# Ordering of gate stores against the gated residual adds on VectorE, and the step count ScalarE waits for before taking the RMS root

A Trainium2 kernel in raw Bass, reviewed for correctness before it was run.

## The reference

~~~python
import jax, jax.numpy as jnp
from jax import lax
import numpy as np
D_MODEL = 2048
BATCH = 1
SEQ = 256
DEPTH = 2
N_MIXERS = 2
N_HEADS = 16
HEAD_DIM = D_MODEL // N_HEADS
Q_BLOCK = 128
CONV_WIDTH = 3
D_FF = 4 * D_MODEL
N_MOD = 6
RMS_EPS = 1e-6
FORGET_BIAS_CENTER = 3.0
kernel_name = 'fox_shortconv_hybrid_adaln'
def rmsnorm(x, gain):
    xf = x.astype(jnp.float32)
    inv = lax.rsqrt(jnp.mean(xf * xf, axis=-1, keepdims=True) + RMS_EPS)
    return (xf * inv).astype(x.dtype) * gain
def modulate(h, shift, scale):
    return h * (1.0 + scale[:, None, :]) + shift[:, None, :]
def fox_attention(q, k, v, log_f):
    B, H, S, Dh = q.shape
    nb = S // Q_BLOCK
    F = jnp.cumsum(log_f.astype(jnp.float32), axis=-1)
    q_blocks = q.reshape(B, H, nb, Q_BLOCK, Dh).transpose(2, 0, 1, 3, 4)
    F_blocks = F.reshape(B, H, nb, Q_BLOCK).transpose(2, 0, 1, 3)
    k_pos = jnp.arange(S)
    scale = HEAD_DIM ** -0.5
    def one_block(args):
        blk, q_i, F_i = args
        s = jnp.einsum('bhqd,bhkd->bhqk', q_i, k).astype(jnp.float32) * scale
        s = s + F_i[..., :, None] - F[..., None, :]
        q_pos = blk * Q_BLOCK + jnp.arange(Q_BLOCK)
        causal = k_pos[None, :] <= q_pos[:, None]
        s = jnp.where(causal, s, -jnp.inf)
        p = jax.nn.softmax(s, axis=-1)
        return jnp.einsum('bhqk,bhkd->bhqd', p.astype(v.dtype), v)
    out = lax.map(one_block, (jnp.arange(nb), q_blocks, F_blocks))
    return out.transpose(1, 2, 0, 3, 4).reshape(B, H, S, Dh)
def fox_mixer(h, w_in, b_f, w_out):
    B, S, D = h.shape
    proj = h @ w_in
    q, k, v, f_logit = jnp.split(proj, [D, 2 * D, 3 * D], axis=-1)
    to_heads = lambda t: t.reshape(B, S, N_HEADS, HEAD_DIM).transpose(0, 2, 1, 3)
    log_f = jax.nn.log_sigmoid((f_logit + b_f).astype(jnp.float32)).transpose(0, 2, 1)
    o = fox_attention(to_heads(q), to_heads(k), to_heads(v), log_f)
    o = o.transpose(0, 2, 1, 3).reshape(B, S, D)
    return o @ w_out
def short_conv_mixer(h, w_in, conv_w, w_out):
    S = h.shape[1]
    proj = h @ w_in
    b_gate, c_gate, u = jnp.split(proj, 3, axis=-1)
    u = c_gate * u
    u_pad = jnp.pad(u, ((0, 0), (CONV_WIDTH - 1, 0), (0, 0)))
    y = sum(conv_w[tap] * u_pad[:, tap:tap + S, :] for tap in range(CONV_WIDTH))
    return (b_gate * y) @ w_out
def sq_relu_mlp(h, w_up, w_down):
    return jnp.square(jax.nn.relu(h @ w_up)) @ w_down
def setup_inputs(seed: int = 0) -> dict:
    key = jax.random.key(seed)
    ks = jax.random.split(key, 16)
    D = D_MODEL
    n_fox = (DEPTH + 1) // 2
    n_conv = DEPTH // 2
    nrm = lambda k, shape, fan_in, mult=1.0: jax.random.normal(k, shape, jnp.float32) * (mult * fan_in ** -0.5)
    return {
        'x': jax.random.normal(ks[0], (BATCH, SEQ, D), jnp.float32),
        'c': jax.random.normal(ks[1], (BATCH, D), jnp.float32),
        'ada_w': nrm(ks[2], (DEPTH, D, N_MOD * D), D, 0.5),
        'ada_b': 0.01 * jax.random.normal(ks[3], (DEPTH, N_MOD * D), jnp.float32),
        'norm_mix': 1.0 + 0.02 * jax.random.normal(ks[4], (DEPTH, D), jnp.float32),
        'norm_mlp': 1.0 + 0.02 * jax.random.normal(ks[5], (DEPTH, D), jnp.float32),
        'fox_w_in': nrm(ks[6], (n_fox, D, 3 * D + N_HEADS), D),
        'fox_b_f': FORGET_BIAS_CENTER + 0.1 * jax.random.normal(ks[7], (n_fox, N_HEADS), jnp.float32),
        'fox_w_out': nrm(ks[8], (n_fox, D, D), D),
        'conv_w_in': nrm(ks[9], (n_conv, D, 3 * D), D),
        'conv_w': nrm(ks[10], (n_conv, CONV_WIDTH, D), CONV_WIDTH),
        'conv_w_out': nrm(ks[11], (n_conv, D, D), D),
        'mlp_w_up': nrm(ks[12], (DEPTH, D, D_FF), D),
        'mlp_w_down': nrm(ks[13], (DEPTH, D_FF, D), D_FF),
        'final_norm': 1.0 + 0.02 * jax.random.normal(ks[14], (D,), jnp.float32),
    }
def reference(x, c, ada_w, ada_b, norm_mix, norm_mlp, fox_w_in, fox_b_f, fox_w_out,
              conv_w_in, conv_w, conv_w_out, mlp_w_up, mlp_w_down, final_norm):
    c_act = jax.nn.silu(c)
    for i in range(DEPTH):
        mod = c_act @ ada_w[i] + ada_b[i]
        sh_mix, sc_mix, g_mix, sh_mlp, sc_mlp, g_mlp = jnp.split(mod, N_MOD, axis=-1)
        h = modulate(rmsnorm(x, norm_mix[i]), sh_mix, sc_mix)
        j = i // N_MIXERS
        if i % N_MIXERS == 0:
            mix = fox_mixer(h, fox_w_in[j], fox_b_f[j], fox_w_out[j])
        else:
            mix = short_conv_mixer(h, conv_w_in[j], conv_w[j], conv_w_out[j])
        x = x + g_mix[:, None, :] * mix
        h = modulate(rmsnorm(x, norm_mlp[i]), sh_mlp, sc_mlp)
        x = x + g_mlp[:, None, :] * sq_relu_mlp(h, mlp_w_up[i], mlp_w_down[i])
    return rmsnorm(x, final_norm)
_drawn_inputs = setup_inputs
def setup_inputs(seed=0):
    import zlib
    import numpy as np
    out = dict(_drawn_inputs(seed))
    spreads = {}
    factors = {'norm_mix': 4.547, 'norm_mlp': 4.27, 'fox_b_f': 64.0, 'final_norm': 7.657}
    for name, (base, spread) in spreads.items():
        noise = np.random.default_rng([zlib.crc32(name.encode()), seed]).standard_normal(out[name].shape)
        drawn = base * np.exp(spread * noise) if base else spread * noise
        out[name] = __import__('jax').numpy.asarray(drawn.astype(out[name].dtype))
    for name, factor in factors.items():
        out[name] = (out[name] * factor).astype(out[name].dtype)
    return out
~~~

## The kernel before

This version failed with a data race:

~~~text
RaceCondition: Single-core race (core 0)
READ(gate) without proper synchronization with prior op WRITE(gate) which is DVE instruction #461, but this READ is only synchronized with DVE instructions through #459.
Prior Instruction I-19182 : DVE TensorTensor wait:S[gate_arrived]>=16 out=[dt.float32@gate_set:[[2048, 128], [1, 512]]] in=[dt.float32@ps_set+3584:[[4096, 128], [1, 512]], dt.float32@gate_set:[[2048, 128], [1, 512]]] op=AluOpType.add  update:S[mod_ready]++1
Current Instruction I-19187 : DVE TensorTensor wait:S[split_used]>=104 out=[dt.float32@scratch_set:[[2048, 128], [1, 1024]]] in=[dt.float32@ps_set:[[4096, 128], [1, 1024]], dt.float32@gate_set:[[2048, 128], [0, 2], [1, 512]]] op=AluOpType.mult  update:S[evacuated0]++1
~~~

Parts that the change does not touch are left out, as marked.

~~~python
from contextlib import ExitStack
import concourse.bass as bass
from concourse import mybir
F32 = mybir.dt.float32
F32R = mybir.dt.float32r
ACT = mybir.ActivationFunctionType
ALU = mybir.AluOpType
AX = mybir.AxisListType
P = 128
D = 2048
T = 256
H = 16
DH = D // H
FF = 4 * D
NMOD = 6
EPS = 1e-6
SCALE = float(DH) ** -0.5
MASKED = -1.0e30
KC = D // P
TT = T // P
NU = 512
NB = NU // P
NG = D // NU
QK = 4
NQ = KC // QK
EK = 2
NE = KC // EK
WR = 4
SLICES = FF // D
VROWS = 96
U_QKV = 0
U_OUT0 = U_QKV + 3 * NG
U_MLP0 = U_OUT0 + NG
U_CONV = U_MLP0 + 2 * NG * SLICES
# ... lines 35 to 37 left out
PARTS = [(0, 0), (0, 1), (0, 2), (0, 3), (0, 4), (0, 5), (1, 0), (1, 1), (1, 3), (1, 2), (1, 4), (1, 5)]
SH_MIX0, SC_MIX0, _, SH_MLP0, SC_MLP0, _, SH_MIX1, SC_MIX1, SH_MLP1, _, SC_MLP1, _ = range(12)
GATE = {(0, 2): 0, (0, 5): 1, (1, 2): 2, (1, 5): 3}
A_START = 2 * NG
ADA = ([(b, n) for n in range(NG) for b in (SC_MIX0, SH_MIX0)]
       + [(b, n) for b in (3, 4, 2, 5, 6, 7, 8, 9, 10, 11) for n in range(NG)])
A_MLP0 = A_START + 3 * NG
A_CONV = A_MLP0 + 4 * NG
A_MLP1 = A_CONV + 2 * NG
A_END = A_MLP1 + NG
RING = 6
START_DVE = 3
DENSE = [2] * 8
LIGHT = [1] * 8
MOST = [2, 2, 2, 2, 2, 2, 1, 1]
HALF = [2, 1, 2, 1, 2, 1, 2, 1]
NONE = [0] * 8
# ... lines 55 to 65 left out
PLAN_QKV = plan([NONE] + [DENSE, LIGHT] + [DENSE, DENSE, LIGHT] * 3 + [MOST, MOST, MOST, [2, 2, 2, 0, 0, 0, 0, 0]])
PLAN_SLICE = plan([NONE, HALF, HALF, HALF, HALF, LIGHT, LIGHT, NONE])
PLAN_CONV = plan([NONE, DENSE, [1] * 7 + [0]] + [MOST, MOST, [1] * 7 + [0]] * 3)
def build(nc, x, c, ada_w, ada_b, norm_mix, norm_mlp, fox_w_in, fox_b_f, fox_w_out,
          conv_w_in, conv_w, conv_w_out, mlp_w_up, mlp_w_down, final_norm, out):
    ctx = ExitStack()
    with ctx:
        def sb(name, shape, dt=F32):
            return ctx.enter_context(nc.sbuf_tensor(name, shape, dt))
        def sem(name):
            return ctx.enter_context(nc.semaphore(name))
        def over(tensors):
            with ExitStack() as shared:
                return [shared.enter_context(nc.sbuf_tensor(*t)) for t in tensors]
# ... lines 80 to 135 left out
        nf_dram = nc.dram_tensor("nf_dram", (2, H, T), F32, kind="Internal").ap()
        ps = ctx.enter_context(nc.psum_tensor("ps", [P, 8, NU], F32))
        SUM = 7
        MIX_GAIN = [vcol[:, 0, KC * (1 + l):KC * (2 + l)] for l in range(2)]
        MLP_GAIN = [vcol[:, 0, KC * (3 + l):KC * (4 + l)] for l in range(2)]
# ... lines 141 to 250 left out
        QKV_SUM, QKV_STORE = sums_of(PLAN_QKV, {2 * NG: (8 * 3 * NG + 5, 8 * 3 * NG + 6), 3 * NG - 1: (123, 123)})
        SLICE_SUM, SLICE_STORE = sums_of(PLAN_SLICE)
        CONV_SUM, CONV_STORE = sums_of(PLAN_CONV)
        @block.sync
        def _(sp):
            sp.dma_start(vrow[0:KC, 0, :], c.rearrange("b (k p) -> (b k) p", p=P)).then_inc(c_arrived, 16)
            def unit(u, w, row0, col, qs_=range(NQ), first=False):
                for q in qs_:
                    if not first:
# ... lines 260 to 292 left out
        def _(pool):
# ... lines 294 to 308 left out
            for t in range(NQ * (A_END - A_START)):
                if t < 2:
                    pool.wait_ge(start_steps, START_DVE * (NQ * A_START - 1 + t))
                    pool.wait_ge(start_used, NQ * A_START - 1 + t)
                else:
                    pool.wait_ge(ada_steps, QK * (t - 1))
                pool.dma_start(ada_raw[:, t % 2], ada_quarter(A_START + t // NQ, t % NQ)).then_inc(ada_arrived[t % 2], 16)
                if t == 1:
                    pool.wait_ge(h_ready, NE)
                    pool.memset(nf_row[:, :, :].bitcast(F32), 0.0).then_inc(nf_zero, 1)
        @block.tensor
        def _(pe):
# ... lines 321 to 365 left out
            def ada_sum(i, slot, is_gate):
                pe.wait_ge(ada_steps, KC * (i - A_START + 1))
                pe.wait_ge(mod_ready, i)
                if is_gate:
                    last = mm(ps[:, SUM, :], ones[:, :], acc[:, slot, :], start=True, stop=True)
# ... lines 371 to 374 left out
                last.then_inc(ada_summed, 1)
            def sums(table, first, n, is_gate, extra=None):
                hooks = {}
                for e in range(NE):
                    calls = []
                    if NE * n + e in table:
                        i = table[NE * n + e]
                        calls.append(lambda i=i: ada_sum(first + i, i % 2, is_gate(i)))
                    if extra is not None and e in extra:
                        calls.append(extra[e])
                    if calls:
# ... lines 386 to 391 left out
            def start_tile(i, q):
                t = NQ * i + q
                if q == 0 and i >= 2:
                    pe.wait_ge(mod_ready, i - 1)
                pe.wait_ge(start_arrived[t % RING], 16 * (t // RING + 1))
                for k in range(QK * q + START_DVE, QK * (q + 1)):
# ... lines 398 to 423 left out
            def h_chunks(i):
                return lambda e: pe.wait_ge(h_ready, NE * i + e + 1)
            first = at(0)
            for i in range(A_START):
                for q in range(NQ):
                    start_tile(i, q)
# ... lines 430 to 435 left out
                    if i >= 2 and i % 2 == 0 and q >= 2:
                        pairs(first, h, ready=h_chunks(0), es=[i - 2 + q - 2])
                start_sum(i)
            pairs(first, h, ready=h_chunks(0), es=[6, 7])
            def forget_logits():
                pe.wait_ge(wf_split, 2)
# ... lines 442 to 499 left out
            for u in range(1, 3 * NG):
# ... lines 501 to 505 left out
                else:
                    extra = {1 if g else 2: lambda: scores(g), 7: lambda: turn_probs(g)}
                pairs(at(u), h, tok_pair if t == 2 else chan_pair, after=sums(QKV_SUM, A_START, u, qkv_gate, extra))
            def mid_chunks(sem_, n):
                return lambda e: e % 2 or pe.wait_ge(sem_, n + e // 2 + 1)
            for n in range(NG):
                hooks = sums(QKV_SUM, A_START, U_OUT0 + n, qkv_gate, None if n else {2: lambda: mix_values(NG - 1)})
                if n == NG - 1:
                    by_block(at(U_OUT0 + n), mid, after=hooks)
# ... lines 515 to 524 left out
            def norm(i):
                pe.wait_ge(mod_ready, (0, A_MLP0, A_CONV, A_MLP1)[i])
                turn_pair(i, 0, [0])
                turn_pair(i, 1, [0])
# ... lines 529 to 532 left out
            def mlp_slice(base, s, l, first_ada=None, is_gate=False, norm_i=None):
                for n in range(2 * NG):
                    un = at_mlp(base, s, n)
                    extra = next_pair(norm_i) if norm_i is not None and n == 0 else None
                    hooks = extra if first_ada is None else sums(SLICE_SUM, first_ada, n, lambda i: is_gate, extra)
                    if n < NG:
                        pairs(un, h, ready=h_chunks(norm_i) if norm_i is not None and n == 0 else None, after=hooks)
                        continue
                    ready = mid_chunks(hid_ready, NG * SLICES * l + NG * s) if n == NG else None
# ... lines 542 to 545 left out
            norm(1)
            mlp_slice(U_MLP0, 0, 0, A_MLP0, True, norm_i=1)
            with pe.Fori(1, SLICES - 1) as s:
                mlp_slice(U_MLP0, s, 0, A_MLP0 + NG * s)
            mlp_slice(U_MLP0, SLICES - 1, 0, A_MLP0 + NG * (SLICES - 1))
            norm(2)
            for i in range(3 * NG):
                pairs(at(U_CONV + i), h, ready=None if i else h_chunks(2),
                      after=sums(CONV_SUM, A_CONV, i, lambda i: i < NG, None if i else next_pair(2)))
            for n in range(NG):
                hooks = sums(CONV_SUM, A_CONV, 3 * NG + n, lambda i: i < NG)
                if n == NG - 1:
                    by_block(at(U_OUT1 + n), mid, after=hooks)
                else:
                    pairs(at(U_OUT1 + n), mid, tok_pair, ready=None if n else mid_chunks(conv_ready, 0), after=hooks)
            norm(3)
            mlp_slice(U_MLP1, 0, 1, A_MLP1, True, norm_i=3)
            with pe.Fori(1, SLICES - 1) as s:
                mlp_slice(U_MLP1, s, 1)
            mlp_slice(U_MLP1, SLICES - 1, 1)
        @block.scalar
        def _(act):
# ... lines 568 to 571 left out
                    act.wait_ge(raw_arrived[e // 2], 16 * (u + 1 + (WR + i) // NE))
                act.wait_ge(split_used, NE * u + i + 1)
                op(w_hi[:, e % WR], raw[:, e // 2, EK * (e % 2):EK * (e % 2 + 1)], ACT.Copy).then_inc(hi_ready, 1)
            def split_first(e):
                if e % 2 == 0:
                    act.wait_ge(raw_arrived[e // 2], 16)
                if e >= WR:
                    act.wait_ge(split_used, e - WR + 1)
                op(w_hi[:, e % WR], raw[:, e // 2, EK * (e % 2):EK * (e % 2 + 1)], ACT.Copy).then_inc(hi_ready, 1)
            def body(un, first=None, after=None, last=False):
                for i in range(NE):
                    if first is not None and i in first:
                        first[i]()
                    if i < WR or not last:
                        split(un.u, i)
                    if after is not None and i in after:
                        after[i]()
            def done(un):
                act.wait_ge(split_used, NE * un.u + NE)
            vec = [(vrow[KC:3 * KC, 0, :], norm_mix.rearrange("l (k p) -> (l k) p", p=P)),
                   (vrow[3 * KC:5 * KC, 0, :], norm_mlp.rearrange("l (k p) -> (l k) p", p=P)),
                   (vrow[5 * KC:6 * KC, 0, :], final_norm.rearrange("(k p) -> k p", p=P)),
                   (vrow[:, 1, :], ada_b[0].rearrange("(k p) -> k p", p=P)),
                   (vrow[0:3 * KC, 3, :], conv_w[0].rearrange("a (k p) -> (a k) p", p=P))]
            bias1 = ada_b[1].rearrange("(k p) -> k p", p=P)
            for b0, part, n in ((6, 0, 2), (8, 3, 1), (9, 2, 1), (10, 4, 2)):
                row = KC * (b0 - 6)
                vec.append((vrow[row:row + KC * n, 2, :], bias1[KC * part:KC * (part + n), :]))
            for dst, src in vec:
                act.dma_start(dst, src).then_inc(vec_arrived, 16)
            act.dma_start(bf[:, :], fox_b_f.rearrange("o h -> h o")).then_inc(vec_arrived, 16)
            act.dma_start(xr[:, :, :], x[0].rearrange("(a p) n -> p a n", p=P)).then_inc(x_arrived, 16)
            act.dma_start(wf[:, :, :], fox_w_in[0].rearrange("(k p) n -> p k n", p=P)[:, :, 3 * D:3 * D + H]).then_inc(wf_arrived, 16)
            act.wait_ge(c_step, 1)
            op(ce[:, 0, :], c_col[:, :], ACT.Exp, scale=-1.0).then_inc(c_exp, 1)
            def square(i, n, a):
                count = i * TT * NG + TT * n + a
                if count:
                    act.wait_ge(squared, count)
                op(hb[:, a, :, :].rearrange("p k t -> p (k t)"), xr[:, a, cols(n)], ACT.Square,
                   accum_out=ss[:, a, n:n + 1]).then_inc(squared, 1)
            def take_root(i, a):
                act.wait_ge(stat_step, 3 if i == 0 else 5 + 10 * (i - 1) + 4 + 4 * a)
                op(root[:, a:a + 1] if i else root[:, :], recip[:, a:a + 1] if i else recip[:, :], ACT.Sqrt
                   ).then_inc(root_ready, 1)
            act.wait_ge(x_arrived, 16)
            for n in range(NG):
                for a in range(TT):
                    square(0, n, a)
            take_root(0, 0)
            split_first(0)
            split_first(1)
            def scale_x(m):
                act.wait_ge(inv_ready, TT)
                if m >= 2:
                    act.wait_ge(x_turned, m - 1)
                for a in range(TT):
                    op(scratch[:, m % 2, a, :], xr[:, a, cols(m)], ACT.Copy, scale=inv[:, a:a + 1]).then_inc(x_scaled, 1)
            def copy_x(m):
                act.wait_ge(x_turned, m + 1)
                op(xnT[:, NB * m:NB * (m + 1), :],
                   ps[:, 2 + 2 * (m % 2):4 + 2 * (m % 2), :].rearrange("p b (j t) -> p (b j) t", t=T),
                   ACT.Copy).then_inc(x_copied, 1)
            scale_x(0)
            scale_x(1)
            copy_x(0)
            scale_x(2)
            copy_x(1)
            scale_x(3)
            copy_x(2)
            copy_x(3)
            act.wait_ge(wf_arrived, 16)
            op(wf_hi[:, :, :], wf[:, :, :], ACT.Copy).then_inc(wf_split, 1)
            def high(i, e):
                act.wait_ge(mod_even, NE * i + e + 1)
                op(h[:, EK * e:EK * (e + 1), 0, :], hb[:, e % 2, :, :], ACT.Copy).then_inc(h_hi, 1)
            def start_pair(e):
                act.wait_ge(gain_ready, e // 2 + 1)
                act.wait_ge(mod_ready, 2 * (e // 2) + 2)
                act.wait_ge(x_copied, e // 2 + 1)
                if e >= 2:
                    act.wait_ge(h_ready, e - 1)
                else:
                    act.wait_ge(squared, TT * NG)
                for j in range(EK):
# ... lines 657 to 714 left out
            for u in range(3 * NG):
# ... lines 716 to 733 left out
                else:
                    body(at(u), {7: lambda: round_qkv(u)}, after)
            def square_after(i, r0, n, a):
                act.wait_ge(added, r0 + n + 1)
                square(i, n, a)
            def residual(un, n, r0, norm_i=None, after=None, last=False):
                hooks = dict(after or {})
                if norm_i is not None and n:
                    hooks[2] = lambda: [square_after(norm_i, r0, n - 1, a) for a in range(TT)]
                if n < NG - 1:
                    body(un, None, hooks)
                    return
                for i in range(WR):
                    split(un.u, i)
                    if i in hooks:
                        hooks[i]()
                if norm_i is not None:
                    act.wait_ge(added0, r0 // NG + 1)
                    square(norm_i, n, 0)
                    take_root(norm_i, 0)
                if not last:
                    split(un.u, 4)
                if norm_i is not None and not last:
                    scale0(norm_i, 0)
                    scale0(norm_i, 1)
                if not last:
                    split(un.u, 5)
                if norm_i is not None:
                    act.wait_ge(added, r0 + NG)
                    square(norm_i, n, 1)
# ... lines 764 to 766 left out
                split(un.u, 6)
                if norm_i is not None:
                    norm_pair(norm_i, 0)
                split(un.u, 7)
                if norm_i is not None:
                    norm_pair(norm_i, 1)
                    scale0(norm_i, 2)
# ... lines 774 to 802 left out
            for n in range(NG):
                residual(at(U_OUT0 + n), n, R_OUT0, 1,
                         None if n else {0: lambda: round_probs(NG - 1), 3: first_gate})
            def hidden(un, n, hid, n_added):
# ... lines 807 to 817 left out
            def mlp_slice(base, s, l, norm_before=None, gate_part=None, norm_after=None, last=False):
                hid = SLICES * NG * l + NG * s
                r0 = (R_MLP0, R_MLP1)[l] + NG * s
                for n in range(NG):
                    un = at_mlp(base, s, n)
                    hooks = {7: lambda: hidden(un, n, hid + n, r0)}
                    if n == 0 and norm_before is not None:
                        hooks.update(rest_of_norm(norm_before))
                        hooks[5] = lambda: load_gate(l, gate_part, r0)
                    body(un, None, hooks)
                for n in range(NG):
                    final = None
# ... lines 830 to 854 left out
            for i in range(3 * NG):
# ... lines 856 to 862 left out
                hooks[7] = (lambda: conv_copy(i)) if t < 2 else (lambda: conv_first_tap(g))
                body(at(U_CONV + i), None, hooks)
            for n in range(NG):
                residual(at(U_OUT1 + n), n, R_OUT1, 3, None if n else {1: lambda: conv_round(NG - 1)})
            mlp_slice(U_MLP1, 0, 1, norm_before=3, gate_part=5)
            with act.Fori(1, SLICES - 1) as s:
# ... lines 869 to 877 left out
        def _(dve):
# ... lines 879 to 884 left out
            def split_first(e):
                split(-1, WR + e)
            def ada_step(k, slot, src, col, steps, count):
                if k == 0:
                    v.tensor_scalar(acc[:, slot, :], src, ca[:, col:col + 1], None, ALU.mult).then_inc(steps, 1)
                else:
                    dve.wait_ge(steps, count)
                    v.scalar_tensor_tensor(acc[:, slot, :], src, ca[:, col:col + 1], acc[:, slot, :],
                                           ALU.mult, ALU.add).then_inc(steps, 1)
            def ada(i0, steps):
                for step in range(*steps):
                    i, k = step // KC, step % KC
                    if k == 0 and (not isinstance(i0, int) or i0 + i > A_START):
                        dve.wait_ge(ada_summed, i0 + i - A_START - 1)
                    q = k // QK
                    if k % QK == 0:
                        dve.wait_ge(ada_arrived[q % 2], 16 * (2 * (i0 + i - A_START) + q // 2 + 1))
                    ada_step(k, i % 2, ada_raw[:, q % 2, k % QK, :], k, ada_steps, KC * (i0 + i - A_START) + k)
            def store_columns(i, col, bank, summed):
                dve.wait_ge(*summed)
                v.tensor_tensor(mod[:, ds(col, NB)], ps[:, bank, 0:NB], bias_of(col), ALU.add).then_inc(mod_ready, 1)
            def bias_of(col):
                return ada_bias[:, ds(col, NB)]
            def ada_store(i, col):
                store_columns(i, col, SUM, (ada_summed, i - A_START + 1))
            def gate_store(i, n, n_gate):
                dve.wait_ge(ada_summed, i - A_START + 1)
                dve.wait_ge(gate_arrived, 16 * n_gate)
                v.tensor_tensor(gate[:, cols(n)], ps[:, SUM, :], gate[:, cols(n)], ALU.add).then_inc(mod_ready, 1)
            def body(un, first=None, after=None, steps=None, i0=0, last=False):
                for i in range(NE):
                    if first is not None and i in first:
                        first[i]()
                    if i < WR or not last:
                        split(un.u, i)
                    if after is not None and i in after:
                        after[i]()
                    if steps is not None:
                        ada(i0, steps[i])
            def done(un):
                dve.wait_ge(split_used, NE * un.u + NE)
            stats = [0]
            def stat(instruction):
                instruction.then_inc(stat_step, 1)
                stats[0] += 1
                dve.wait_ge(stat_step, stats[0])
            def inverse_rms(a, calls):
                stat(v.reciprocal(recip[:, a], ms[:, a]))
# ... lines 933 to 962 left out
            def gain_of(i, n, scale, gains):
                c0 = slice(NB * n, NB * (n + 1)) if n is not None else slice(0, KC)
                v.scalar_tensor_tensor(gain[:, c0], mod[:, KC * scale + c0.start:KC * scale + c0.stop], 1.0, gains[:, c0],
                                       ALU.add, ALU.mult).then_inc(gain_ready, 1)
# ... lines 967 to 974 left out
            def start_stats():
# ... lines 976 to 978 left out
                inverse_rms(slice(0, TT), 0)
            for i in range(A_START):
                for q in range(NQ):
                    start_tile(i, q)
                    if i and q == 0:
                        start_store(i - 1)
                        if i % 2 == 1:
                            dve.wait_ge(vec_ready, 2)
                            dve.wait_ge(mod_ready, i)
                            gain_of(0, i // 2, SC_MIX0, MIX_GAIN[0])
                    if (i, q) == (0, 1):
# ... lines 990 to 994 left out
                    if i % 2 == 0 and i and q in (1, 2):
                        low(0, i - 2 + q - 1)
            start_store(A_START - 1)
            low(0, NE - 2)
            low(0, NE - 1)
# ... lines 1000 to 1052 left out
                    v.tensor_tensor(vs[:, :, 1, :], un.tok(), vs[:, :, 0, :].bitcast(F32),
                                    ALU.subtract).then_inc(evacuated[un.par], 1)
                    return
                dst = (qs, ks)[t]
                v.scalar_tensor_tensor(dst[:, :, 1, :], un.chan(), SCALE if t == 0 else 1.0, dst[:, :, 0, :].bitcast(F32),
                                       ALU.mult, ALU.subtract).then_inc(evacuated[un.par], 1)
            def stores(table, n, store, extra=None):
                hooks = dict(extra or {})
                for e in range(NE):
                    if NE * n + e in table:
                        i = table[NE * n + e]
                        other = hooks.get(e)
                        hooks[e] = (lambda i=i, other=other: [store(i), other and other()])
                return hooks
            def qkv_store(i):
                b, n = ADA[A_START + i]
                if PARTS[b] in GATE:
                    gate_store(A_START + i, n, GATE[PARTS[b]] + 1)
                else:
                    ada_store(A_START + i, KC * b + NB * n)
            def conv_store(i):
                b, n = ADA[A_CONV + i]
                if PARTS[b] in GATE:
                    gate_store(A_CONV + i, n, GATE[PARTS[b]] + 1)
                else:
                    ada_store(A_CONV + i, KC * b + NB * n)
            for u in range(3 * NG):
                g, t = u // 3, u % 3
                extra = {}
                if u == 0:
                    for i in range(WR, NE - 1):
                        split(0, i)
                    low_qkv(0)
                    split(0, NE - 1)
                    continue
                if t == 0:
                    extra = {0: lambda: low_probs(g - 1), 3: lambda: low_attn(g - 1)}
                elif t == 1 and g == 0:
                    extra = {1: forget_logits, 3: forget_log, 5: forget_copy, 7: forget_rows}
                elif t == 2:
                    extra = {3: lambda: maxima(g), 5: lambda: normalise(g)}
                body(at(u), {7: lambda: low_qkv(u)}, stores(QKV_STORE, u, qkv_store, extra), PLAN_QKV[0][u], A_START)
            def add_gated(un, n, r):
                done(un)
                tmp = scratch[:, n % 2, :, :]
                v.tensor_tensor(tmp, un.tok(), gate[:, cols(n)].rearrange("p (o n) -> p o n", o=1).broadcast_to([P, TT, NU]),
                                ALU.mult).then_inc(evacuated[un.par], 1)
                dve.wait_ge(evacuated[un.par], un.before + 1)
                v.tensor_tensor(xr[:, :, cols(n)], xr[:, :, cols(n)], tmp, ALU.add).then_inc(added, 1)
            def add_block(un, n, a, closed):
                tmp = scratch[:, n % 2, a, :]
                mult = v.tensor_tensor(tmp, ps[:, 2 * un.par + a, :], gate[:, cols(n)], ALU.mult)
                if a == 0:
                    mult.then_inc(gated0, 1)
                    dve.wait_ge(gated0, closed + 1)
                else:
                    mult.then_inc(evacuated[un.par], 1)
                    dve.wait_ge(evacuated[un.par], un.before + 1)
                v.tensor_tensor(xr[:, a, cols(n)], xr[:, a, cols(n)], tmp, ALU.add).then_inc(added0 if a == 0 else added, 1)
            def stats_early(i):
                dve.wait_ge(squared, TT * NG * i + TT * (NG - 1))
                stat(v.tensor_reduce(ss_part[:, :], ss[:, :, 0:NG - 1], AX.X, ALU.add))
                v.tensor_scalar(ss_part[:, :], ss_part[:, :], D * EPS, None, ALU.add).then_inc(stat_step, 1)
                stats[0] += 1
            def stats_block(i, a):
                dve.wait_ge(squared, TT * NG * i + TT * (NG - 1) + a + 1)
                dve.wait_ge(stat_step, stats[0])
                stat(v.tensor_scalar(ms[:, a:a + 1], ss[:, a, NG - 1:NG], ss_part[:, a:a + 1], 1.0 / D, ALU.add, ALU.mult))
                inverse_rms(slice(a, a + 1), TT * i - 1 + a)
            def scale1(i, m):
                dve.wait_ge(inv_ready, TT * i + 2)
                if m >= 2:
                    dve.wait_ge(h_turned, NE * (i - 1) + 2 * m - 2)
                v.tensor_scalar(scratch[:, m % 2, 1, :], xr[:, 1, cols(m)], inv[:, 1:2], None, ALU.mult).then_inc(scaled1, 1)
            def norm_pair(i, e):
                shift = (0, SH_MLP0, SH_MIX1, SH_MLP1)[i]
                k = EK * e + 1
                dve.wait_ge(gain_ready, NG + i)
                dve.wait_ge(h_turned, NE * (i - 1) + e + 1)
                if e >= 2:
                    dve.wait_ge(h_ready, NE * i + e - 1)
                v.tensor_scalar(hb[:, e % 2, 1, :], ps[:, 5 + 2 * (e % 2), 0:T], gain[:, k:k + 1],
                                mod[:, KC * shift + k:KC * shift + k + 1], ALU.mult, ALU.add).then_inc(mod_odd, 1)
                low(i, e)
            def rest_of_norm(i):
                return {0: lambda: [norm_pair(i, 3), scale1(i, 3)], 1: lambda: norm_pair(i, 4), 2: lambda: norm_pair(i, 5),
                        3: lambda: norm_pair(i, 6), 4: lambda: norm_pair(i, 7)}
            def norm_gain(i):
                scale, gains, stored = ((0, None, 0), (SC_MLP0, MLP_GAIN[0], A_START + 2 * NG),
                                        (SC_MIX1, MIX_GAIN[1], A_MLP0 + 3 * NG), (SC_MLP1, MLP_GAIN[1], A_MLP1))[i]
                dve.wait_ge(mod_ready, stored)
                gain_of(i, None, scale, gains)
            def output(n):
                dve.wait_ge(final_arrived, 16)
                dve.wait_ge(added, R_MLP1 + NG * (SLICES - 1) + n + 1)
                v.tensor_tensor(y[:, :, cols(n)], xr[:, :, cols(n)],
                                final_row[:, cols(n)].rearrange("p (o n) -> p o n", o=1).broadcast_to([P, TT, NU]),
                                ALU.mult).then_inc(final_step, 1)
            def output_block(n, a):
                dve.wait_ge(*((added0, R_MLP1 // NG + SLICES), (added, R_MLP1 + NG * SLICES))[a])
                v.tensor_tensor(y[:, a, cols(n)], xr[:, a, cols(n)], final_row[:, cols(n)], ALU.mult).then_inc(final_step, 1)
            def output_scale(a):
                dve.wait_ge(inv_ready, TT * 4 + a + 1)
                v.tensor_scalar(y[:, a, 0:D // 2], y[:, a, 0:D // 2], inv[:, a:a + 1], None, ALU.mult).then_inc(y_ready[a], 1)
            def residual(un, n, r, norm_i=None, after=None, steps=None, i0=0, last=False):
                hooks = dict(after or {})
                if n < NG - 1:
                    body(un, {7: lambda: add_gated(un, n, r + n)}, hooks, steps, i0)
                    return
                for i in range(WR):
                    split(un.u, i)
                    if i in hooks:
                        hooks[i]()
                    if steps is not None:
                        ada(i0, steps[i])
                if norm_i is not None:
                    stats_early(norm_i)
                    if not last:
                        norm_gain(norm_i)
                closed = r // NG if isinstance(r, int) else closed_of(r)
                dve.wait_ge(block0_done, closed + 1)
                add_block(un, n, 0, closed)
                if last:
                    output_block(n, 0)
                    stats_block(norm_i, 0)
                    output_scale(0)
                else:
                    split(un.u, 4)
                    if norm_i is not None:
                        stats_block(norm_i, 0)
                    split(un.u, 5)
                done(un)
                add_block(un, n, 1, closed)
                if last:
                    output_block(n, 1)
                    stats_block(norm_i, 1)
                    output_scale(1)
                    return
                if norm_i is not None:
                    stats_block(norm_i, 1)
                    scale1(norm_i, 0)
                    scale1(norm_i, 1)
                    norm_pair(norm_i, 0)
                split(un.u, 6)
                if norm_i is not None:
                    norm_pair(norm_i, 1)
                split(un.u, 7)
                if norm_i is not None:
                    scale1(norm_i, 2)
                    norm_pair(norm_i, 2)
            for n in range(NG):
                u = U_OUT0 + n
                extra = None if n else {0: lambda: low_probs(NG - 1), 3: lambda: low_attn(NG - 1)}
                residual(at(u), n, R_OUT0, 1, stores(QKV_STORE, u, qkv_store, extra), PLAN_QKV[0][u], A_START)
            def low_hidden(n, hid):
                dve.wait_ge(hid_hi, hid + 1)
                v.tensor_tensor(mid[:, NB * n:NB * (n + 1), 1, :],
                                scratch[:, n % 2, :, :].rearrange("p a n -> p (a n)").rearrange("p (j t) -> p j t", j=NB),
                                mid[:, NB * n:NB * (n + 1), 0, :].bitcast(F32), ALU.subtract).then_inc(hid_ready, 1)
            def mlp_slice(base, s, l, i0=None, store=None, norm_before=None, norm_after=None, last=False):
                hid = SLICES * NG * l + NG * s
                r = (R_MLP0, R_MLP1)[l] + NG * s
                for n in range(2 * NG):
                    un = at_mlp(base, s, n)
                    extra = {}
                    if n == 0 and norm_before is not None:
                        extra = rest_of_norm(norm_before)
                    if 0 < n <= NG:
                        extra[0] = lambda: low_hidden(n - 1, hid + n - 1)
                    if last and n > NG:
                        extra[1] = lambda: output(n - NG - 1)
                    hooks = extra if store is None else stores(SLICE_STORE, n, store, extra)
                    steps = None if store is None else PLAN_SLICE[0][n]
                    if n < NG:
                        body(un, None, hooks, steps, i0)
                    else:
                        residual(un, n - NG, r, norm_after, hooks, steps, i0, last=last and n == 2 * NG - 1)
            def gate_of(layer, first):
                return lambda n: gate_store(first + n, n, GATE[(layer, 5)] + 1)
            mlp_slice(U_MLP0, 0, 0, A_MLP0, gate_of(0, A_MLP0), norm_before=1)
            with dve.Fori(1, SLICES - 1) as s:
                closed_of = lambda r: R_MLP0 // NG + s
                mlp_slice(U_MLP0, s, 0, A_MLP0 + NG * s,
                          lambda n: ada_store(A_MLP0 + NG * s + n, KC * SH_MIX1 + KC * (s - 1) + NB * n))
            mlp_slice(U_MLP0, SLICES - 1, 0, A_MLP0 + NG * (SLICES - 1),
                      lambda n: ada_store(A_MLP0 + NG * (SLICES - 1) + n, KC * SH_MLP1 + NB * n), norm_after=2)
            def conv_input(g):
                un = at(U_CONV + 3 * g + 2)
# ... lines 1241 to 1261 left out
            for i in range(3 * NG):
# ... lines 1263 to 1268 left out
                elif t == 2:
                    extra = {7: lambda: conv_input(g)}
                body(at(U_CONV + i), None, stores(CONV_STORE, i, conv_store, extra), PLAN_CONV[0][i], A_CONV)
            for n in range(NG):
                extra = None if n else {0: lambda: conv_taps(NG - 1), 2: lambda: conv_low(NG - 1)}
                residual(at(U_OUT1 + n), n, R_OUT1, 3, stores(CONV_STORE, 3 * NG + n, conv_store, extra))
            mlp_slice(U_MLP1, 0, 1, A_MLP1, gate_of(1, A_MLP1), norm_before=3)
            with dve.Fori(1, SLICES - 1) as s:
                closed_of = lambda r: R_MLP1 // NG + s
                mlp_slice(U_MLP1, s, 1)
            mlp_slice(U_MLP1, SLICES - 1, 1, norm_after=4, last=True)
_INS = ['x', 'c', 'ada_w', 'ada_b', 'norm_mix', 'norm_mlp', 'fox_w_in', 'fox_b_f', 'fox_w_out', 'conv_w_in',
        'conv_w', 'conv_w_out', 'mlp_w_up', 'mlp_w_down', 'final_norm']
def kernel(**inputs):
# ... lines 1283 to 1288 left out
    for name in _INS:
        a = _np.ascontiguousarray(inputs[name])
        arrays[f"in_{name}_dram"] = a
        args.append(nc.dram_tensor(f"in_{name}_dram", a.shape, _mybir.dt.from_np(a.dtype), kind="ExternalInput").ap())
    args.append(nc.dram_tensor("out_dram", (1, T, D), F32, kind="ExternalOutput").ap())
# ... lines 1294 to 1297 left out
~~~

## The change

Each residual add on VectorE multiplies a projection in PSUM by a gate that VectorE itself has just finished with a bias add, so the change makes it wait on `mod_ready` for that gate column block before the multiply. A helper, `gate_ready`, maps the residual's base index to the first adaLN block of its gate, and acts only in the phases that produce a new gate. The `stat_step` value that ScalarE waits for before the square root of the reciprocal mean square is also restated, as `10 * i + 4 * a`.

~~~diff
--- before.py
+++ after.py
@@ -610,9 +610,9 @@
                     act.wait_ge(squared, count)
                 op(hb[:, a, :, :].rearrange("p k t -> p (k t)"), xr[:, a, cols(n)], ACT.Square,
                    accum_out=ss[:, a, n:n + 1]).then_inc(squared, 1)
             def take_root(i, a):
-                act.wait_ge(stat_step, 3 if i == 0 else 5 + 10 * (i - 1) + 4 + 4 * a)
+                act.wait_ge(stat_step, 3 if i == 0 else 10 * i + 4 * a)
                 op(root[:, a:a + 1] if i else root[:, :], recip[:, a:a + 1] if i else recip[:, :], ACT.Sqrt
                    ).then_inc(root_ready, 1)
             act.wait_ge(x_arrived, 16)
             for n in range(NG):
@@ -1091,10 +1091,17 @@
                     extra = {1: forget_logits, 3: forget_log, 5: forget_copy, 7: forget_rows}
                 elif t == 2:
                     extra = {3: lambda: maxima(g), 5: lambda: normalise(g)}
                 body(at(u), {7: lambda: low_qkv(u)}, stores(QKV_STORE, u, qkv_store, extra), PLAN_QKV[0][u], A_START)
+            def gate_ready(r, n):
+                if not isinstance(r, int):
+                    return
+                first = {R_OUT0: A_START + 2 * NG, R_MLP0: A_MLP0, R_OUT1: A_CONV, R_MLP1: A_MLP1}.get(r)
+                if first is not None:
+                    dve.wait_ge(mod_ready, first + n + 1)
             def add_gated(un, n, r):
                 done(un)
+                gate_ready(r, n)
                 tmp = scratch[:, n % 2, :, :]
                 v.tensor_tensor(tmp, un.tok(), gate[:, cols(n)].rearrange("p (o n) -> p o n", o=1).broadcast_to([P, TT, NU]),
                                 ALU.mult).then_inc(evacuated[un.par], 1)
                 dve.wait_ge(evacuated[un.par], un.before + 1)
@@ -1156,9 +1163,9 @@
                 v.tensor_scalar(y[:, a, 0:D // 2], y[:, a, 0:D // 2], inv[:, a:a + 1], None, ALU.mult).then_inc(y_ready[a], 1)
             def residual(un, n, r, norm_i=None, after=None, steps=None, i0=0, last=False):
                 hooks = dict(after or {})
                 if n < NG - 1:
-                    body(un, {7: lambda: add_gated(un, n, r + n)}, hooks, steps, i0)
+                    body(un, {7: lambda: add_gated(un, n, r)}, hooks, steps, i0)
                     return
                 for i in range(WR):
                     split(un.u, i)
                     if i in hooks:
@@ -1169,8 +1176,9 @@
                     stats_early(norm_i)
                     if not last:
                         norm_gain(norm_i)
                 closed = r // NG if isinstance(r, int) else closed_of(r)
+                gate_ready(r, n)
                 dve.wait_ge(block0_done, closed + 1)
                 add_block(un, n, 0, closed)
                 if last:
                     output_block(n, 0)
~~~

## The check

The check is the build for the chip, then a run in the instruction-level simulator with its race detector on. The run must end, and the outputs must be finite and agree with the reference within bounds. The ways it can end:

A. it passes
B. a data race: two accesses to the same memory (SBUF, PSUM or DRAM) that nothing orders, a PSUM bank conflict among them
C. a semaphore race: a wait that different increments can meet, or an increment or clear that is not ordered with a wait and can change what the wait sees
D. deadlock or hang: instructions wait on each other for ever, whether the build finds the cycle, the simulator stops, or the run times out
E. NaN or inf turns up in an output or on the way
F. wrong values: finite, but they differ from the reference by more than the check allows
G. a read of memory that was never written or still holds another tile's data, or an access out of bounds
H. the build refuses the kernel: no space, an operand or instruction that the hardware rules do not allow, or a check of the builder such as low-precision accumulation
I. the chip stops the program with an error

## The review, before the run

**The reported race.** `gate_store` writes `gate[:, cols(n)]` on VectorE, and `add_gated` reads it a few instructions later. Queue order alone does not make that safe: the Trainium skill's VectorE page says a same-engine read after write needs a semaphore. `dve.wait_ge(mod_ready, first + n + 1)` supplies it.

The map is right. `ADA` puts the four gates at 16–19, 20–23, 36–39 and 44–47. These match `A_START + 2 * NG`, `A_MLP0`, `A_CONV` and `A_MLP1`.

**Can the new wait block on itself?** Waiter and incrementer are both VectorE, so the store must come first in program order.
- OUT0, n=0: the table override stores at 102 (unit 12, e=6), and the add is the `first` hook at e=7. Safe.
- OUT0, n=1 and 2: blocks finish at unit 13 e=0 and unit 14 e=1, well before e=7.
- OUT0, n=3: the override 123 is unit 15 e=3, inside the `range(WR)` loop and before `gate_ready`. Safe.
- MLP slice 0: the fourth gate finishes at unit 6 e=7, leaving the first hooks of unit 7 for the store. This relies on the hidden `sums_of` default.
- Conv: `PLAN_CONV` totals 128 steps, and its gate blocks finish by unit 6. Safe.
- Fori slices return early because `r` is symbolic. VectorE has already waited on all four stores in slice 0.

Passing `r` instead of `r + n` is consistent, since `add_gated` used `r` nowhere else.

**Step count.** `stats_early` gives 2 steps. Each `stats_block` gives one for `ms` plus those in `inverse_rms`. Strides of 4 and 10 imply three steps per single-column `inverse_rms`. The new formula needs 6 steps from `start_stats`, the old one 5. Six is plausible if one step runs once per column, but the body is hidden. Either way, the awaited value is reached only inside `stats_block(norm_i, a)`.

**Least trusted place: the last residual block with a norm (OUT0, n=3, unit 15).** The earlier failure stopped at n=0, so this code has not been exercised by the run shown.

ScalarE order:
- `split(un.u, 0..3)`
- wait `added0`
- `square(norm_i, n, 0)`
- `take_root(norm_i, 0)`, which waits `stat_step >= 10`
- only then `split(un.u, 4)`

VectorE order:
- `add_block(un, n, 0, closed)`, which raises `added0`
- `split(un.u, 4)`
- only then `stats_block(norm_i, 0)`

VectorE's `split` body is hidden, but it must form the low part as raw minus `w_hi`. It therefore needs ScalarE's `hi_ready` for the same chunk. The indices agree: `split_first(e)` is `split(-1, WR + e)` on VectorE, and ScalarE's `split` fills chunk `WR + i`. So `split(15, 4)` needs `hi_ready >= 8*15 + 4 + 4 + 1 = 129`.

ScalarE has issued 128 highs when it reaches `take_root`. At that point `stat_step` is the start total plus 2, about 7 or 8, below both the old value 9 and the new value 10. The remaining steps sit behind VectorE's `split(15, 4)`. ScalarE waits for VectorE's statistics, and VectorE waits for ScalarE's high half. TensorE cannot break this, since neither semaphore is its own. Correcting the count does not remove the cycle.

The neighbouring pairs are ordered consistently. ScalarE's `split(5)` follows `scale0`, and VectorE's follows `stats_block(0)`. Block 1 has `split(5)` before the root on both engines. Only chunk 4 is crossed.

**Other checks.**
- `added` rises 4 per residual and `added0` by 1, matching `r0 + NG` and `r0 // NG + 1`.
- `squared` reaches 8i+6 before `stats_early`, through hook 2.
- Reuse of `scratch` by `scale0` and `scale1` with m = 0 and 1 is ordered by `added0`, `added` and `inv_ready`.
- No shape, dtype or numeric path changes.

Chances: A 0.06, B 0.09, C 0.02, D 0.77, E 0.01, F 0.02, G 0.01, H 0.01, I 0.01.

Forecast: D

## The result

The version deadlocked.

~~~text
DeadlockException: Deadlock detected!
simulate(): machine quiescent with 23 timeline(s) still parked — deadlock:
  core 0 I-1139: parked on SemWait { wait: SyncWait { sync_type: semaphore, id: 133, ant_name: Some("ada_steps"), wait_mode: sem_ge_imm, wait_value: Some(196), wait_reg: None }, receive_overhead_ns: 8 }
  core 0 I-15962: parked on SemWait { wait: SyncWait { sync_type: semaphore, id: 143, ant_name: Some("stat_step"), wait_mode: sem_ge_imm, wait_value: Some(10), wait_reg: None }, receive_overhead_ns: 8 }
  core 0 I-15964: parked on DeviceAcquire { device: Engine { engine: Activation, component: WAIT_STAGE }, role: OTHER, parts: DeviceParts { mask: 65535, mode: 0 } }
  core 0 I-19342: parked on SemWait { wait: SyncWait { sync_type: semaphore, id: 137, ant_name: Some("hi_ready"), wait_mode: sem_ge_imm, wait_value: Some(129), wait_reg: None }, receive_overhead_ns: 7 }
  core 0 I-19344: parked on DeviceAcquire { device: Engine { engine: DVE, component: WAIT_STAGE }, role: OTHER, parts: DeviceParts { mask: 65535, mode: 0 } }
  core 0 I-22491: parked on SemWait { wait: SyncWait { sync_type: semaphore, id: 138, ant_name: Some("split_ready"), wait_mode: sem_ge_reg, wait_value: None, wait_reg: Some("SP_tmp_308") }, receive_overhead_ns: 0 }
  core 0 I-4513: parked on DeviceAcquire { device: Engine { engine: PE, component: WAIT_STAGE }, role: OTHER, parts: DeviceParts { mask: 65535, mode: 0 } }
  core 0 I-4513: parked on SemWait { wait: SyncWait { sync_type: semaphore, id: 146, ant_name: Some("scaled0"), wait_mode: sem_ge_imm, wait_value: Some(1), wait_reg: None }, receive_overhead_ns: 29 }
  core 0 I-4514: parked on DeviceAcquire { device: Engine { engine: PE, component: WAIT_STAGE }, role: OTHER, parts: DeviceParts { mask: 65535, mode: 0 } }
  core 0 I-4516: parked on DeviceAcquire { device: Engine { engine: PE, component: WAIT_STAGE }, role: OTHER, parts: DeviceParts { mask: 65535, mode: 0 } }
  core 0 I-4517: parked on DeviceAcquire { device: Engine { engine: PE, component: WAIT_STAGE }, role: OTHER, parts: DeviceParts { mask: 65535, mode: 0 } }
  core 0 I-4519: parked on DeviceAcquire { device: Engine { engine: PE, component: WAIT_STAGE }, role: OTHER, parts: DeviceParts { mask: 65535, mode: 0 } }
  core 0 I-4520: parked on DeviceAcquire { device: Engine { engine: PE, component: WAIT_STAGE }, role: OTHER, parts: DeviceParts { mask: 65535, mode: 0 } }
  core 0 I-4522: parked on DeviceAcquire { device: Engine { engine: PE, component: WAIT_STAGE }, role: OTHER, parts: DeviceParts { mask: 65535, mode: 0 } }
[cut]
~~~

## The repair

A later version passed the same check. Against the failing version:

~~~diff
--- before.py
+++ after.py
@@ -744,21 +744,22 @@
                     body(un, None, hooks)
                     return
                 for i in range(WR):
                     split(un.u, i)
                     if i in hooks:
                         hooks[i]()
                 if norm_i is not None:
                     act.wait_ge(added0, r0 // NG + 1)
                     square(norm_i, n, 0)
-                    take_root(norm_i, 0)
                 if not last:
                     split(un.u, 4)
+                if norm_i is not None:
+                    take_root(norm_i, 0)
                 if norm_i is not None and not last:
                     scale0(norm_i, 0)
                     scale0(norm_i, 1)
                 if not last:
                     split(un.u, 5)
                 if norm_i is not None:
                     act.wait_ge(added, r0 + NG)
                     square(norm_i, n, 1)
                     take_root(norm_i, 1)
~~~

## Why

**The fault.** Two engines place the same two pieces of work in opposite orders in the residual block with `n == NG - 1` that is followed by a norm.

ScalarE, in code order, before the repair:
1. `split(un.u, i)` for i in 0..3
2. `act.wait_ge(added0, r0 // NG + 1)` and `square(norm_i, n, 0)`
3. `take_root(norm_i, 0)`, which waits on `stat_step`
4. `split(un.u, 4)`, which raises `hi_ready`

VectorE, in code order:
1. `add_block(un, n, 0, closed)`, which raises `added0`
2. `split(un.u, 4)`, whose wait on `hi_ready` is in lines left out but appears in the message
3. `stats_block(norm_i, 0)`, which raises `stat_step`

ScalarE's waiter (3) stands before the increment VectorE needs (4). VectorE's waiter (2) stands before the increments ScalarE needs (3). So ScalarE waits for VectorE's statistics, and VectorE waits for ScalarE's high half of the same chunk.

**The numbers.** For `norm_i` = 1 and a = 0, the new formula `10 * i + 4 * a` gives 10. That is the wait of I-15962, `stat_step` at 10.

The block is unit `U_OUT0 + 3` = 15. ScalarE's splits run `WR` = 4 chunks ahead, so `split(15, 4)` makes chunk 8·15 + 4 + 4 = 128 counted from 0, the 129th increment. I-19342 waits for `hi_ready` at 129. ScalarE has made 128.

`stats_early(1)` adds two steps to the start total, which is 6 if the new formula is right. `stat_step` then stands at 8, and the missing steps are in `stats_block`. The start total itself is in lines left out.

**The other semaphore waits in the printed part of the message fit this.** I-4513 on TensorE wants `scaled0` at 1, which comes from `scale0(1, 0)`, behind `take_root` on ScalarE. Pool's `ada_steps` at 196 is `QK * (t - 1)` for t = 50. `PLAN_QKV` yields 192 steps, and the next come only in the first MLP slice, which VectorE has not reached. The loader's wait on `split_ready` is also consistent with stalled splitting, though its value is held in a register.

**The repair.** Moving `take_root(norm_i, 0)` below `split(un.u, 4)` gives ScalarE the order VectorE already has: chunk 4 first, then the statistics and the root. The 129th `hi_ready` no longer depends on `stat_step` reaching 10. No wait is weakened or removed, and this cures the cycle. The later version passed the same check.

Three of the norms the moved line serves have `split(un.u, 4)` beside it: after `U_OUT0` (1), after the last slice of the first MLP (2) and after `U_OUT1` (3). All had the same crossing; only the first was reached by the failing run. In the final residual, `last` skips `split(un.u, 4)` on both engines, so that block had no crossing and the repair leaves its order unchanged.

**What has nothing to do with it.** `gate_ready` and passing `r` in place of `r + n` concern the earlier race. The failing run got past the read of `gate` in unit 12, where the version before had stopped, and reported no race.

The new `take_root` count did not create the deadlock. The old value, 9, is also above 8, and the crossed order was already in the version before, whose run stopped at the race in unit 12. That the old count would deadlock here is not run. Whether it was wrong by one is not settled by any run that isolates it; the passing version keeps 10.

## On a chip

It would hang on a chip as well: the hang-debugging page of the Trainium skill lists an unsatisfiable set of semaphore waits as a cause of hangs, and its TensorE page calls the ScalarE and VectorE queues strict FIFO, so neither engine can pass its blocked instruction. This rests on those pages and on the code; no run on a chip is shown.

## The review in hindsight

The review was right, and its letter follows from the cause it named. The deciding step was to write both engines' order for unit 15 side by side and to count the chunk. It derived "`split(15, 4)` needs `hi_ready >= 8*15 + 4 + 4 + 1 = 129`" against a root that waits for `stat_step >= 10`, and the tool printed both values. It also saw that "Correcting the count does not remove the cycle", and that the earlier run had stopped in unit 12, so it did not take the later code as proven.

One real flaw is its reach. It named only "OUT0, n=3, unit 15". The same lines serve the calls with `norm_after=2` and with norm 3 in the `U_OUT1` loop, and both carry the same crossing. The visible calls show this on VectorE; on ScalarE the call for norm 3 is visible and the one for norm 2 is in lines left out.

## What to carry to other kernels

When a run stops at a first fault, the code behind it has not been tested: check it as if new when that fault is fixed. Where two in-order engines exchange signals both ways in one stretch, write out each one's waits and increments in order and look for a pair that is crossed. Changing a wait's count does not cure a crossing while the count still needs an increment that stands behind the other engine's wait, and lowering it further gives up the order it was there for; moving the wait, together with the instruction it guards, behind the increment the other engine needs can. Then list every call that shares the moved lines.
